# A change to a kernel

A Trainium2 kernel in raw Bass. Each change is traced through the code before it is run; then its result is given, and at the end why.

## The inputs

From the reference program:

~~~python
D_MODEL = 1024
BATCH = 1
SEQ = 512
DEPTH = 1
POOL_WIDTH = D_MODEL // 2
POOL_WINDOWS = (2, 4, 8, 16)
POOL_GROUPS = len(POOL_WINDOWS)
POOL_GROUP_DIM = POOL_WIDTH // POOL_GROUPS
SSM_WIDTH = D_MODEL // 2
SSM_GROUP_DIM = 16
SSM_GROUPS = SSM_WIDTH // SSM_GROUP_DIM
SSM_STATE = 64
N_BRANCHES = 2
IN_WIDTH = POOL_WIDTH + SSM_WIDTH + N_BRANCHES * D_MODEL
MEM_LEN = 256
X_HEADS = 4
X_HEAD_DIM = D_MODEL // X_HEADS
N_EXPERT_GROUPS = 4
EXPERTS_PER_GROUP = 4
N_EXPERTS = N_EXPERT_GROUPS * EXPERTS_PER_GROUP
TOP_K_IN_GROUP = 2
D_EXPERT = 512
RMS_EPS = 1e-6
DT_MIN = 1e-3
DT_MAX = 1e-1
kernel_name = "hybrid_pool_s5_xattn_hmoe"
~~~

The reference program's inputs, by name, type and shape:

~~~text
x: float32 [1, 512, 1024]
mem: float32 [1, 256, 1024]
norm_mix: float32 [1, 1024]
w_in: float32 [1, 1024, 3072]
pool_w: float32 [1, 4, 128, 128]
pool_scale: float32 [1, 512]
ssm_a_re: float32 [1, 32, 64]
ssm_a_im: float32 [1, 32, 64]
ssm_log_dt: float32 [1, 32]
ssm_b_re: float32 [1, 32, 64, 16]
ssm_b_im: float32 [1, 32, 64, 16]
ssm_c_re: float32 [1, 32, 16, 64]
ssm_c_im: float32 [1, 32, 16, 64]
ssm_d: float32 [1, 512]
glu_w: float32 [1, 512, 512]
glu_b: float32 [1, 512]
br_pool: float32 [1, 512, 1024]
br_ssm: float32 [1, 512, 1024]
w_out: float32 [1, 1024, 1024]
norm_x: float32 [1, 1024]
norm_mem: float32 [1, 1024]
x_wq: float32 [1, 1024, 1024]
x_wkv: float32 [1, 1024, 2048]
x_wo: float32 [1, 1024, 1024]
norm_ffn: float32 [1, 1024]
router_g_w: float32 [1, 1024, 4]
router_g_b: float32 [1, 4]
router_e_w: float32 [1, 1024, 4, 4]
router_e_b: float32 [1, 4, 4]
exp_w1: float32 [1, 16, 1024, 512]
exp_w3: float32 [1, 16, 1024, 512]
exp_w2: float32 [1, 16, 512, 1024]
norm_final: float32 [1024]
~~~

## The kernel

This version passes the check below. Parts that the changes do not touch are left out, as marked.

~~~python
import math
from contextlib import ExitStack
import concourse.bass as bass
from concourse import mybir
from concourse.alu_op_type import AluOpType as ALU
P = 128
SEQ, D, MEM = 512, 1024, 256
NT, KD, MT = SEQ // P, D // P, MEM // P
HALF = 512
POOL_G, SSM_G, SSM_C, SSM_N = 4, 32, 16, 64
LCH = 8
NCH = SEQ // LCH
SUP = 8
HEADS, HD = 4, 256
NE, F = 16, 512
CAP = 96
N_OVER = (2 * SEQ) // CAP
N_TILES = NE + N_OVER
SLOTS = N_TILES * CAP
RING = 6
RAW = 3
PADT = 16
EPS = 1e-6
BANKS = 8
def bass_hybrid_decoder_layer(nc: bass.Bass, x, mem, norm_mix, w_in, pool_w, pool_scale, ssm_a_re, ssm_a_im,
# ... lines 26 to 30 left out
    ACT, AX = mybir.ActivationFunctionType, mybir.AxisListType
    ctx = ExitStack()
    with ctx:
        places = {}
        def sb(name, shape, dt=f32):
            places[name] = -(-nc.sbuf_base // 32) * 32
            return ctx.enter_context(nc.sbuf_tensor(name, shape, dt))
        def sem(name):
            return ctx.enter_context(nc.semaphore(name))
# ... lines 40 to 48 left out
        before = sb("before", [P, P])
# ... lines 50 to 58 left out
        def rounded(name, shape):
            return nc.alloc_sbuf_tensor_at(name + "_r", shape, f32r, offset=places[name])
# ... lines 61 to 88 left out
        W = G_lo.rearrange("p (g x s j) -> p g x s j", g=SSM_G, x=2, s=SUP)
# ... lines 90 to 117 left out
        zp = areg[:, 2048:].rearrange("p (k t) -> p k t", k=POOL_G)
# ... lines 119 to 121 left out
        memT, mem_hi, mem_lo = (r.rearrange("p (k t) -> p k t", k=KD) for r in (memreg[:, :], ring_r[5][:, 0:2048], memreg_r[:, :]))
# ... lines 123 to 126 left out
        AR = areg
        def ar(at, n):
            return AR[:, at:at + n]
# ... lines 130 to 159 left out
        zsT = [greg[:, 2048 + 768 * a:2048 + 768 * a + KD * CAP].rearrange("p (k t) -> p k t", k=KD) for a in range(2)]
        silu = [greg[:, 3584 + 384 * a:3584 + 384 * a + 4 * CAP] for a in range(2)]
        hid = [greg[:, 4352 + 384 * a:4352 + 384 * a + 4 * CAP].rearrange("p (k t) -> p k t", k=4) for a in range(2)]
        hid_hi, hid_lo = ([greg_r[:, at_ + 384 * a:at_ + 384 * a + 4 * CAP].rearrange("p (k t) -> p k t", k=4) for a in range(2)]
                          for at_ in (7168, 4352))
        ysb = [greg[0:CAP, 5120 + D * a:5120 + D * (a + 1)] for a in range(2)]
        yg1, yg2 = ([r[:, 2048 * a + c * D:2048 * a + (c + 1) * D] for r in (kvreg, greg) for a in range(2)] for c in range(2))
        bank = [ctx.enter_context(nc.psum_tensor(f"bank{i}", [P, HALF], f32)) for i in range(BANKS)]
        kern_d = nc.dram_tensor("kern_d", [SSM_G, SSM_C, 15 * SSM_C], f32, kind="Internal").ap()
        z_d = nc.dram_tensor("z_d", [SEQ, D], f32, kind="Internal").ap()
        inv_d = nc.dram_tensor("inv_d", [SLOTS, 1], i32, kind="Internal").ap()
        y_d = nc.dram_tensor("y_d", [SLOTS, D], f32, kind="Internal").ap()
# ... lines 172 to 177 left out
        psum_filled, act_drained, dve_drained = sem("psum_filled"), sem("act_drained"), sem("dve_drained")
# ... lines 179 to 186 left out
        mem_rounded, mem_split = sem("mem_rounded"), sem("mem_split")
# ... lines 188 to 198 left out
        xg_used, zs_ready, up_done, gate_done = sem("xg_used"), sem("zs_ready"), sem("up_done"), sem("gate_done")
        w2_hi, w2_lo, hid_exact, hid_rounded = (sem(n) for n in ("w2_hi", "w2_lo", "hid_exact", "hid_rounded"))
        silu_ready, hid_ready, down_done = sem("silu_ready"), sem("hid_ready"), sem("down_done")
# ... lines 202 to 208 left out
        ORDER = []
        def jobs(name, n, engine):
            ORDER.extend((name, i, engine) for i in range(n))
# ... lines 212 to 234 left out
        ROWS = [((0, 1), None), ((2, 3), 0), ((4, 6), 1), ((5,), None), ((7,), 2), ((), 3)]
# ... lines 236 to 257 left out
        AT = {(n, i): k for k, (n, i, _) in enumerate(ORDER)}
# ... lines 259 to 262 left out
        def filled(name, i):
            return AT[name, i] + 1
        def drained(name, i):
            e, n = at[AT[name, i]]
            return (act_drained if e == "act" else dve_drained), n
        def bank_of(name, i):
            return bank[AT[name, i] % BANKS]
        wcol = lambda w, c: w[0, :, HALF * c:HALF * (c + 1)].rearrange("(k p) n -> p k n", p=P)
        FRONT = [("v", wcol(w_in, 1), ("v", 3)), ("z", wcol(w_in, 0), ("zp", 3)),
# ... lines 272 to 281 left out
        NF = len(FRONT)
        CH = {n: i for i, (n, _, _) in enumerate(FRONT)}
        front_loads = [16 * sum(1 for i in range(NF) if i % RAW == s and FRONT[i][0] != "toep") for s in range(RING)]
        def loaded(name):
            c = CH[name]
            if name == "toep":
                return toep_loaded, 16 * LCH
            return slot_loaded[c % RAW], 16 * sum(1 for i in range(c % RAW, c + 1, RAW) if FRONT[i][0] != "toep")
        def chunk(name, k, of=ring):
            return of[CH[name] % RAW][:, 0:(k * D if k == 4 and name != "glu" else k * HALF)].rearrange("p (k n) -> p k n", k=k)
        SPLIT = ["k0", "k1", "v0", "v1", "g0", "g1", "g2", "g3", "bp", "bs", "o0", "o1", "q0", "q1", "w0", "w1"]
        def hi_slot(name):
            return RAW + SPLIT.index(name) % 2
        def parts(name, k):
            return ring_r[hi_slot(name)][:, :].rearrange("p (k n) -> p k n", k=k), chunk(name, k, ring_r)
        def expert_slot(e, c):
            return 3 * e + c
        def expert_chunk(slot, k):
            return ring[slot][:, :].rearrange("p (k n) -> p k n", k=k)
# ... lines 301 to 304 left out
        def _(sp):
            for t in range(NT):
                sp.dma_start(h[:, t, :], x[0, P * t:P * (t + 1), :]).then_inc(x_loaded[t], 16)
            for c, (name, src, _) in enumerate(FRONT):
# ... lines 309 to 329 left out
                sp.dma_start(dst, src).then_inc(slot_loaded[c % RAW], 16)
            def load_expert(e, a, used, order=(0, 1, 2)):
                for c in order:
                    if used:
                        sp.wait_ge(*used[c])
                    s = expert_slot(a, c)
                    src = (w13[c] if c < 2 else w2v)[bass.ds(e, 1)].rearrange("e p k n -> p (e k) n")
                    sp.dma_start(expert_chunk(s, 8 if c < 2 else 4), src).then_inc(slot_loaded[s], 16)
            load_expert(0, 0, [(psum_filled, filled(*job)) for job in (("wo2", 6), ("wo2", 7), ("q", 7))], (2, 0, 1))
            load_expert(1, 1, [(psum_filled, filled("wo2", 7))] * 3)
            with sp.Fori(1, NE // 2) as i:
                for a in range(2):
                    load_expert(2 * i + a, a, [(up_done, 2 * i + a - 1), (gate_done, 2 * i + a - 1),
                                               (down_done, 4 * i + 2 * a - 2)])
            sp.wait_ge(tiles_ready, 1)
            n_over = sp.value_load(tile_i[0:1, N_OVER:N_OVER + 1], min_val=0, max_val=N_OVER)
            with sp.If(n_over > 0):
                with sp.Fori(0, n_over) as k:
                    ex = sp.value_load(tile_i[0:1, bass.ds(k, 1)], min_val=0, max_val=NE - 1)
                    sp.wait_ge(down_done, 2 * NE)
                    sp.wait_ge(o_down, k + 1)
                    for c in range(3):
                        src = (w13[c] if c < 2 else w2v)[bass.ds(ex, 1)].rearrange("e p k n -> p (e k) n")
                        sp.dma_start(expert_chunk(c, 8 if c < 2 else 4), src).then_inc(o_w, 16)
                sp.nop()
            with sp.Else():
# ... lines 356 to 362 left out
        def _(pool):
# ... lines 364 to 381 left out
            pool.dma_start(kern_d.rearrange("g c x -> (g c) x")[:, 0:7 * SSM_C].rearrange("(p r) x -> p r x", p=P),
                           zeros.rearrange("p (r x) -> p r x", r=4)).then_inc(zero_stored, 16)
            pool.dma_start(inv_d.rearrange("(p r) o -> p (r o)", p=CAP), zeros[0:CAP, 0:N_TILES].bitcast(i32)).then_inc(inv_zeroed, 16)
            for gi in range(POOL_G):
                w = 2 << gi
                for c in range(w - 1):
                    pool.memset(cntinv[:, gi, c:c + 1], 1.0 / (c + 1))
                ins = pool.memset(cntinv[:, gi, w - 1:], 1.0 / w)
            ins.then_inc(counts_ready, 1)
            for c in range(2):
                pool.wait_ge(mem_rounded, c + 1)
                pool.tensor_tensor(out=mem_lo[:, 4 * c:4 * c + 4, :], in0=memT[:, 4 * c:4 * c + 4, :], in1=mem_hi[:, 4 * c:4 * c + 4, :],
                                   op=ALU.subtract).then_inc(mem_split, 1)
            for name in ("k0", "k1", "v0", "v1"):
                for c in range(2):
                    half = slice(2048 * c, 2048 * (c + 1))
                    s_ = CH[name] % RAW
                    pool.wait_ge(weight_hi, 2 * SPLIT.index(name) + c + 1)
                    pool.tensor_tensor(out=ring_r[s_][:, half], in0=ring[s_][:, half], in1=ring_r[hi_slot(name)][:, half],
                                       op=ALU.subtract).then_inc(kv_lo, 1)
            pool.wait_ge(psum_filled, filled("mix", 3))
            pool.dma_start(rw[:, :, 0:4], router_g_w[0].rearrange("(k p) n -> p k n", p=P)).then_inc(router_loaded, 16)
            pool.dma_start(rw[:, :, 4:20], router_e_w[0].rearrange("(k p) g n -> p k (g n)", p=P)).then_inc(router_loaded, 16)
            pool.wait_ge(psum_filled, filled("bs", 7))
            pool.dma_start(h, x[0].rearrange("(t p) d -> p t d", p=P)).then_inc(h_loaded, 16)
            pool.wait_ge(ys_ready, 4)
            pool.dma_start(gain_ffn, norm_ffn.partition_broadcast(P).rearrange("p a d -> p (a d)")).then_inc(gains_loaded, 16)
            pool.dma_start(gain_fin, norm_final.partition_broadcast(P)).then_inc(gains_loaded, 16)
            pool.wait_ge(psum_filled, filled("q", 7))
            pool.dma_start(rb[:, 0:4], router_g_b.partition_broadcast(P).rearrange("p a n -> p (a n)")).then_inc(gains_loaded, 16)
# ... lines 412 to 427 left out
            def gather(e, a):
                pool.tensor_copy(idx_one[:, :], idx_first[:, bass.ds(e, 1)] if not isinstance(e, int) else idx_first[:, e:e + 1]).then_inc(idx_ready, 1)
                pool.wait_ge(idx_ready, e + 1)
                pool.sem_inc(pool_tick, 1)
                pool.indirect_dma_start(out=xg[a], out_offset=None, in_=z_d,
                                        in_offset=bass.IndirectOffsetOnAxis(ap=idx_one[:, :], axis=0)).then_inc(gathered[a], 16)
# ... lines 434 to 474 left out
        def _(act):
# ... lines 476 to 480 left out
            def link(ins):
                steps[0] += 1
                ins.then_inc(act_step, 1)
                act.wait_ge(act_step, steps[0])
# ... lines 485 to 492 left out
            for t in range(NT):
                act.wait_ge(x_rstd, t // 2 + 1)
                act.activation(h[:, t, :], h[:, t, :], ACT.Copy, scale=rs_x[:, t:t + 1]).then_inc(x_normed, 1)
            act.dma_start(cload[:, :, 0:64], ssm_c_re[0].rearrange("(t g) c n -> (g c) t n", t=4)).then_inc(ssmb_loaded, 16)
            act.dma_start(cload[:, :, 64:128], ssm_c_im[0].rearrange("(t g) c n -> (g c) t n", t=4)).then_inc(ssmb_loaded, 16)
# ... lines 498 to 504 left out
            def v_drained(lo, hi):
                for m in range(lo, hi):
                    act.wait_ge(psum_filled, filled("v", m))
                    act.activation(vT[:, m, :], bank_of("v", m)[:, :], ACT.Copy).then_inc(act_drained, 1)
            v_drained(0, 2)
            act.wait_ge(psum_filled, filled("cT", 0))
            b = bank_of("cT", 0)
            act.activation(Cy[0:64], b[0:64, :], ACT.Copy)
            act.activation(Cy[64:128], b[64:128, :], ACT.Copy, scale=-1.0)
            act.activation(Cw[0:64], b[64:128, :], ACT.Copy, scale=-1.0)
            act.activation(Cw[64:128], b[0:64, :], ACT.Copy, scale=-1.0).then_inc(act_drained, 1)
            v_drained(2, 4)
            act.wait_ge(mem_loaded, 16)
            for t in range(MT):
                act.activation(msq[:, t, :], mem_tok[:, t, :], ACT.Square, scale=1 / 32, accum_out=ss_m[:, t:t + 1]).then_inc(mem_squared, 1)
            act.wait_ge(mem_squared, MT)
            for m in range(4):
                act.wait_ge(psum_filled, filled("zp", m))
                act.activation(zp[:, m, PADT:], bank_of("zp", m)[:, :], ACT.Copy).then_inc(act_drained, 1)
            def round_weights(name):
                j = SPLIT.index(name)
                act.wait_ge(*loaded(name))
                if j >= 2:
                    act.wait_ge(psum_filled, filled(*FRONT[CH[SPLIT[j - 2]]][2]))
                for c in range(2):
                    half = slice(2048 * c, 2048 * (c + 1))
                    act.activation(ring_r[hi_slot(name)][:, half], ring[CH[name] % RAW][:, half], ACT.Copy).then_inc(weight_hi, 1)
            round_weights("k0")
            for c in range(2):
                act.wait_ge(*drained("memT", 2 + c))
                act.activation(mem_hi[:, 4 * c:4 * c + 4, :], memT[:, 4 * c:4 * c + 4, :], ACT.Copy).then_inc(mem_rounded, 1)
            for q in range(8):
                act.wait_ge(psum_filled, filled("bT", q))
                act.activation(bpow_m[:, 4 * q:4 * q + 4, :], bank_of("bT", q)[:, :].rearrange("p (g m) -> p g m", g=4),
                               ACT.Copy).then_inc(act_drained, 1)
            for q in range(8):
                act.wait_ge(psum_filled, filled("kern", q))
                act.activation(kern_sb[:, 4 * q:4 * q + 4, :], bank_of("kern", q)[0:SSM_C, :].rearrange("p (g m) -> p g m", g=4),
                               ACT.Copy).then_inc(act_drained, 1)
            act.wait_ge(*drained("kern", 7))
            act.dma_start(kern_d[:, :, 7 * SSM_C:].rearrange("g c x -> c g x"), kern_sb).then_inc(kern_stored, 16)
            round_weights("k1")
            act.wait_ge(pool_diff, POOL_G)
            for l in range(LCH):
                act.wait_ge(psum_filled, filled("vl", l))
                act.activation(vj[:, :, LCH - 1 - l, :], bank_of("vl", l)[0:NCH, :].rearrange("p (g c) -> p g c", g=SSM_G),
                               ACT.Copy).then_inc(act_drained, 1)
            act.wait_ge(kern_stored, 16)
            for q in range(4):
                act.wait_ge(psum_filled, filled("vch", q))
                act.activation(vch[:, 8 * q:8 * q + 8, :], bank_of("vch", q)[:, :].rearrange("p (g q) -> p g q", g=8),
                               ACT.Copy).then_inc(act_drained, 1)
            for q in range(4):
                act.wait_ge(psum_filled, filled("st", q))
# ... lines 559 to 561 left out
                act.activation(hin[0:64, gs, 1, :], b[64:128], ACT.Copy, scale=-1.0)
                act.activation(hin[64:128, gs, 1, :], b[0:64], ACT.Copy).then_inc(act_drained, 1)
            act.wait_ge(cols_loaded, 80)
            for g_ in range(4):
                act.wait_ge(psum_filled, filled("mix", g_))
                act.activation(ypT[:, g_, :], bank_of("mix", g_)[:, :], ACT.Copy, scale=pscale[:, g_:g_ + 1]).then_inc(act_drained, 1)
            for m in range(4):
                if m == 2:
                    round_weights("v0")
                act.wait_ge(psum_filled, filled("kk", m))
                act.activation(kT[:, 2 * m:2 * m + 2, :], bank_of("kk", m)[:, :].rearrange("p (k m) -> p k m", k=2),
                               ACT.Copy).then_inc(act_drained, 1)
            round_weights("v1")
            for n in range(4):
# ... lines 576 to 578 left out
                act.activation(vm[:, n % 2, HALF * (n // 2):HALF * (n // 2 + 1)], bank_of("vv", n)[:, :],
                               ACT.Copy).then_inc(act_drained, 1)
            for k in range(KD):
                act.activation(u_hi[:, k, :], uT[:, k, :], ACT.Copy).then_inc(u_rounded, 1)
            round_weights("g1")
            def gates(lo, hi):
                for m in range(lo, hi):
                    act.wait_ge(psum_filled, filled("gate", m))
                    act.activation(gT[:, m, :], bank_of("gate", m)[:, :], ACT.Sigmoid).then_inc(act_drained, 1)
            gates(0, 6)
            round_weights("g2")
            gates(6, 8)
            for m in range(4):
                act.wait_ge(*drained("yT", m))
                act.activation(ygT[:, m, :], vT[:, m, :], ACT.Gelu_apprx_tanh).then_inc(gelu_ready, 1)
            for m in range(4):
                act.activation(yp_hi[:, m, :], ypT[:, m, :], ACT.Copy).then_inc(yp_rounded, 1)
            for m in range(4):
                act.wait_ge(psum_filled, filled("glu", m))
                act.activation(vT[:, m, :], bank_of("glu", m)[:, :], ACT.Sigmoid, bias=glub[:, m:m + 1]).then_inc(act_drained, 1)
            for m in range(4):
                act.wait_ge(ys_ready, m + 1)
                act.activation(ys_hi[:, m, :], ysT[:, m, :], ACT.Copy).then_inc(ys_rounded, 1)
            gates(8, 10)
            round_weights("g3")
# ... lines 604 to 608 left out
            for m in range(KD):
                act.wait_ge(mg_exact, m + 1)
                act.activation(mg_hi[:, m, :], gT[:, m, :], ACT.Copy).then_inc(mg_rounded, 1)
            round_weights("o1")
            def round_hn(t):
                for n in range(2):
                    act.wait_ge(*drained("hT", 2 * t + n))
                    act.activation(hn_hi[:, 4 * n:4 * n + 4, P * t:P * (t + 1)], hnT[:, 4 * n:4 * n + 4, P * t:P * (t + 1)],
                                   ACT.Copy).then_inc(hn_rounded, 1)
            for t in range(NT):
                act.wait_ge(*drained("wo1", 2 * t + 1))
# ... lines 620 to 627 left out
            for m in range(8):
                act.wait_ge(psum_filled, filled("q", m))
                act.activation(qT[:, m, :], bank_of("q", m)[:, :], ACT.Copy).then_inc(act_drained, 1)
                if m == 5:
                    round_weights("w0")
            def probs(hd):
                for n in range(2):
                    act.wait_ge(neg_max, 2 * hd + n + 1)
                    if hd >= 2 and n == 0:
                        act.wait_ge(psum_filled, filled("pT", 2 * hd - 3))
                    b = bank_of("sc", 2 * hd + n)[:, :].rearrange("p (t m) -> p t m", t=2)
                    for s in range(2):
                        t = 2 * n + s
                        ins = act.activation(prob[:, hd % 2, t, :], b[:, s, :], ACT.Exp, scale=HD ** -0.5,
                                             bias=nmax[:, 4 * hd + t:4 * hd + t + 1], accum_out=esum[:, 4 * hd + t:4 * hd + t + 1])
                    ins.then_inc(act_drained, 1)
            def round_o(hd):
                for n in range(2):
                    act.wait_ge(*drained("pv", 2 * hd + n))
                    act.activation(o_hi[:, 2 * hd + n, :], oT[:, 2 * hd + n, :], ACT.Copy).then_inc(o_rounded, 1)
            for hd in range(HEADS + 1):
                if hd < HEADS:
                    probs(hd)
                if hd >= 1:
                    for n in range(2):
                        act.wait_ge(psum_filled, filled("pT", 2 * (hd - 1) + n))
                        act.activation(probT[:, (hd - 1) % 2, n, :], bank_of("pT", 2 * (hd - 1) + n)[:, :], ACT.Copy).then_inc(act_drained, 1)
                if hd == 0:
                    round_weights("w1")
# ... lines 657 to 659 left out
            def z_transposed(t):
                for n in range(2):
                    act.wait_ge(psum_filled, filled("zT", 2 * t + n))
                    act.activation(zT[:, 4 * n:4 * n + 4, P * t:P * (t + 1)],
                                   bank_of("zT", 2 * t + n)[:, :].rearrange("p (k t) -> p k t", k=4), ACT.Copy).then_inc(act_drained, 1)
            for t in range(NT):
                act.wait_ge(*drained("wo2", 2 * t + 1))
# ... lines 667 to 679 left out
            def expert(e, a, i, n_st):
                act.wait_ge(slot_loaded[expert_slot(a, 2)], front_loads[expert_slot(a, 2)] + 16 * i + 16)
                if not isinstance(e, int) or e > 0:
                    act.wait_ge(down_done, 2 * e)
                for c in range(2):
                    half = slice(2048 * c, 2048 * (c + 1))
                    act.activation(ureg_r[:, half], ring[expert_slot(a, 2)][:, half], ACT.Copy).then_inc(w2_hi, 1)
                act.wait_ge(up_done, e + 1)
                act.wait_ge(hid_ready, e + 1)
                act.activation(silu[a], bank[2 + 4 * a][:, 0:4 * CAP], ACT.Silu).then_inc(silu_ready, 1)
                act.wait_ge(down_done, 2 * e + 2)
                if n_st is not None:
                    act.wait_ge(y_stored[a], n_st)
                act.activation(ysb[a][:, HALF:D], bank[5][0:CAP, :], ACT.Copy).then_inc(y_act, 1)
                act.wait_ge(y_act, e + 2)
                act.wait_ge(y_dve, e + 2)
                act.dma_start(y_d[bass.ds(e * CAP, CAP), :], ysb[a]).then_inc(y_stored[a], 16)
# ... lines 697 to 705 left out
            with act.If(n_over > 0):
                act.wait_ge(rows_filled, 32)
                with act.Fori(0, n_over) as k:
                    act.wait_ge(o_up, k + 1)
                    act.activation(silu[0], bank[2][:, 0:4 * CAP], ACT.Silu).then_inc(o_silu, 1)
                    act.wait_ge(o_y, k + 1)
                    act.dma_start(y_d[bass.ds((k + NE) * CAP, CAP), :], ysb[0]).then_inc(o_stored, 16)
# ... lines 713 to 723 left out
        def _(dve):
            V = nc.vector
            steps = [0]
            def link(ins):
                steps[0] += 1
                ins.then_inc(dve_step, 1)
                dve.wait_ge(dve_step, steps[0])
            def tt(o_, a, b, op):
                return V.tensor_tensor(out=o_, in0=a, in1=b, op=op)
            def ts(o_, a, s1, op0, s2=None, op1=None):
                if op1 is None:
                    return V.tensor_scalar(o_, a, s1, None, op0)
                return V.tensor_scalar(o_, a, s1, s2, op0, op1)
# ... lines 737 to 754 left out
            def transposed(name, i, dst, gain):
                dve.wait_ge(psum_filled, filled(name, i))
                tt(dst, bank_of(name, i)[:, :].rearrange("p (k t) -> p k t", k=4), gain.unsqueeze(2).to_broadcast([P, 4, P]),
                   ALU.mult).then_inc(dve_drained, 1)
# ... lines 759 to 762 left out
            TWO_PI = 2 * math.pi
# ... lines 764 to 766 left out
            MAGIC = 1.5 * 2.0 ** 23
# ... lines 768 to 799 left out
            LR, LI, FR, FI = (lamL[:, n, :] for n in range(4))
            over_c = lambda a: a.unsqueeze(2).to_broadcast([P, SSM_G, SSM_C])
            dve.wait_ge(ssmb_loaded, 64)
            def swapped(dst, src):
                link(ts(dst[0:64], src[64:128], -1.0, ALU.mult))
                link(V.tensor_copy(dst[64:128], src[0:64]))
# ... lines 806 to 831 left out
            def scaled(dst, a, b, lo, n):
                four = [P, SSM_G, n, SSM_C]
                bc = lambda v: gc(v).unsqueeze(2).to_broadcast(four)
                pr, pi = (pw[:, lo:lo + n, x_, :].rearrange("p k g -> p g k").unsqueeze(3).to_broadcast(four) for x_ in range(2))
                tmp = gtmp_k[:, :, 0:n, :]
                link(tt(dst, bc(a), pr, ALU.mult))
                link(tt(tmp, bc(b), pi, ALU.mult))
                return tt(dst, dst, tmp, ALU.add)
# ... lines 840 to 869 left out
            def lo_of(lo, exact, hi):
                return tt(lo, exact, hi, ALU.subtract)
            def weights_lo(name):
                j = SPLIT.index(name)
                for c in range(2):
                    half = slice(2048 * c, 2048 * (c + 1))
                    s_ = CH[name] % RAW
                    dve.wait_ge(weight_hi, 2 * j + c + 1)
                    lo_of(ring_r[s_][:, half], ring[s_][:, half], ring_r[hi_slot(name)][:, half]).then_inc(weight_lo, 1)
# ... lines 879 to 881 left out
            S = stmp[:, 1024:1536].rearrange("p (g x s) -> p g x s", g=SSM_G, x=2)
# ... lines 883 to 960 left out
            def normed(t):
                dve.wait_ge(h_squared, t + 1)
                rstd(rs_h[:, t:t + 1], ss_h[:, t:t + 1])
                ts(xn[:, t, :], h[:, t, :], rs_h[:, t:t + 1], ALU.mult).then_inc(h_normed, 1)
            def h_transposed(t):
                for n in range(2):
                    transposed("hT", 2 * t + n, hnT[:, 4 * n:4 * n + 4, P * t:P * (t + 1)], gain_x[:, 4 * n:4 * n + 4])
            def residual(name, i):
                dve.wait_ge(psum_filled, filled(name, i))
                hs = h[:, i // 2, HALF * (i % 2):HALF * (i % 2 + 1)]
                tt(hs, hs, bank_of(name, i)[:, :], ALU.add).then_inc(dve_drained, 1)
            def hn_remainder(t):
                for n in range(2):
                    at_ = (slice(None), slice(4 * n, 4 * n + 4), slice(P * t, P * (t + 1)))
                    dve.wait_ge(hn_rounded, 2 * t + n + 1)
                    lo_of(hn_lo[at_], hnT[at_], hn_hi[at_]).then_inc(hn_split, 1)
# ... lines 977 to 991 left out
            def maxima(hd):
                for n in range(2):
                    dve.wait_ge(psum_filled, filled("sc", 2 * hd + n))
                    at_ = 4 * hd + 2 * n
                    link(V.tensor_reduce(out=rmax[:, at_:at_ + 2], in_=bank_of("sc", 2 * hd + n)[:, :].rearrange("p (t m) -> p t m", t=2),
                                         axis=AX.X, op=ALU.max))
                    ts(nmax[:, at_:at_ + 2], rmax[:, at_:at_ + 2], -HD ** -0.5, ALU.mult).then_inc(neg_max, 1)
            def divide(hd):
                for n in range(2):
                    dve.wait_ge(*drained("sc", 2 * hd + n))
                    at_ = 4 * hd + 2 * n
                    link(V.reciprocal(rsum[:, at_:at_ + 2], esum[:, at_:at_ + 2]))
                    for s in range(2):
                        t = 2 * n + s
                        ins = ts(prob[:, hd % 2, t, :], prob[:, hd % 2, t, :], rsum[:, at_ + s:at_ + s + 1], ALU.mult)
                    ins.then_inc(prob_ready, 1)
            maxima(0)
            def o_remainder(hd):
                for n in range(2):
                    dve.wait_ge(o_rounded, 2 * hd + n + 1)
                    lo_of(o_lo[:, 2 * hd + n, :], oT[:, 2 * hd + n, :], o_hi[:, 2 * hd + n, :]).then_inc(o_split, 1)
            for hd in range(HEADS + 1):
# ... lines 1014 to 1021 left out
                if hd >= 1:
                    for n in range(2):
                        dve.wait_ge(psum_filled, filled("pv", 2 * (hd - 1) + n))
                        V.tensor_copy(oT[:, 2 * (hd - 1) + n, :], bank_of("pv", 2 * (hd - 1) + n)[:, :]).then_inc(dve_drained, 1)
            o_remainder(HEADS - 2)
            o_remainder(HEADS - 1)
            dve.wait_ge(gains_loaded, 64)
            def logits_of(t):
                dve.wait_ge(psum_filled, filled("route", t))
                tt(logits[:, t, :], bank_of("route", t)[:, 0:20], rb, ALU.add).then_inc(dve_drained, 1)
            for t in range(NT):
                for n in range(2):
# ... lines 1034 to 1050 left out
            def first_max(mask, top, src, t_a, t_b):
                link(V.tensor_reduce(out=top, in_=src, axis=AX.X, op=ALU.max))
                link(tt(t_a, src, t4(top), ALU.is_equal))
                link(tt(t_a, t_a, n4(desc), ALU.mult))
                link(V.tensor_reduce(out=t_b, in_=t_a, axis=AX.X, op=ALU.max))
                link(tt(mask, t_a, t4(t_b), ALU.is_equal))
            gmask, esel, top1, top2, e2 = q4[2], q4[3], q4[4], q4[5], q4[6]
            first_max(gmask, r4[3], lg, q4[7], r4[4])
            tt(q4[1], lg, t4(r4[3]), ALU.subtract).then_inc(g_shift, 1)
            le4 = le.rearrange("p t (g e) -> p t g e", g=4)
            link(tt(e64[0].rearrange("p t (g e) -> p t g e", g=4), le4, gmask.unsqueeze(3).to_broadcast([P, NT, 4, 4]), ALU.mult))
# ... lines 1062 to 1067 left out
            first_max(top2, r4[6], e2, q4[7], r4[4])
            tt(r4[2], r4[6], r4[5], ALU.subtract).then_inc(e_shift, 1)
            for n, tm in ((1, top1), (2, top2)):
                link(tt(e64[n].rearrange("p t (g e) -> p t g e", g=4), gmask.unsqueeze(3).to_broadcast([P, NT, 4, 4]),
# ... lines 1072 to 1105 left out
            dve.wait_ge(psum_filled, filled("index", 0))
            V.tensor_copy(idx_first[:, :], bank_of("index", 0)[0:CAP, 0:NE]).then_inc(dve_drained, 1)
            dve.wait_ge(*drained("index", 0))
            dve.sem_inc(first_ready, 1)
# ... lines 1110 to 1136 left out
            def rows_transposed(e, a):
                dve.wait_ge(xg_used, e + 1)
                V.tensor_copy(zsT[a][:, 0:4, :], bank[0][:, 0:4 * CAP].rearrange("p (k t) -> p k t", k=4))
                V.tensor_copy(zsT[a][:, 4:8, :], bank[1][:, 0:4 * CAP].rearrange("p (k t) -> p k t", k=4)).then_inc(zs_ready, 1)
            def expert(e, a):
                for c in range(2):
                    half = slice(2048 * c, 2048 * (c + 1))
                    s_ = expert_slot(a, 2)
                    dve.wait_ge(w2_hi, 2 * e + c + 1)
                    lo_of(ring_r[s_][:, half], ring[s_][:, half], ureg_r[:, half]).then_inc(w2_lo, 1)
                dve.wait_ge(silu_ready, e + 3)
                dve.wait_ge(gate_done, e + 1)
                tt(hid[a].rearrange("p k t -> p (k t)"), silu[a], bank[3 + 4 * a][:, 0:4 * CAP], ALU.mult).then_inc(hid_exact, 1)
                dve.wait_ge(hid_exact, e + 1)
                V.tensor_copy(hid_hi[a], hid[a]).then_inc(hid_rounded, 1)
                dve.wait_ge(hid_rounded, e + 1)
                lo_of(hid_lo[a], hid[a], hid_hi[a]).then_inc(hid_ready, 1)
            def left(e, a, n_st):
                dve.wait_ge(down_done, 2 * e + 1)
                if n_st is not None:
                    dve.wait_ge(y_stored[a], n_st)
                V.tensor_copy(ysb[a][:, 0:HALF], bank[4][0:CAP, :]).then_inc(y_dve, 1)
            rows_transposed(0, 0)
            expert(0, 0)
            rows_transposed(1, 1)
            left(0, 0, None)
# ... lines 1163 to 1177 left out
            with dve.If(n_over > 0):
                with dve.Fori(0, n_over) as k:
                    dve.wait_ge(o_xT, k + 1)
                    V.tensor_copy(zsT[0][:, 0:4, :], bank[0][:, 0:4 * CAP].rearrange("p (k t) -> p k t", k=4))
                    V.tensor_copy(zsT[0][:, 4:8, :], bank[1][:, 0:4 * CAP].rearrange("p (k t) -> p k t", k=4)).then_inc(o_zs, 1)
                    dve.wait_ge(o_silu, k + 1)
                    dve.wait_ge(o_gate, k + 1)
                    tt(hid[0].rearrange("p k t -> p (k t)"), silu[0], bank[3][:, 0:4 * CAP], ALU.mult).then_inc(o_hid, 1)
                    dve.wait_ge(o_down, k + 2)
                    dve.wait_ge(y_stored[0], 8 * NE)
                    V.tensor_copy(ysb[0][:, 0:HALF], bank[4][0:CAP, :])
                    V.tensor_copy(ysb[0][:, HALF:D], bank[5][0:CAP, :]).then_inc(o_y, 1)
                dve.nop()
            with dve.Else():
# ... lines 1192 to 1203 left out
        def _(pe):
            def claim(name, i):
                n = AT[name, i]
                assert ORDER[n][:2] == (name, i) and n == claimed[0]
                claimed[0] += 1
                if n >= BANKS:
                    pe.wait_ge(*drained(*ORDER[n - BANKS][:2]))
                return bank[n % BANKS]
            claimed = [0]
            def mm(o_, l_, r_, first, last):
                return nc.tensor.matmul(o_, lhsT=l_, rhs=r_, start=first, stop=last)
            def tr(o_, i_, p=P):
                return nc.tensor.transpose(o_, i_, ident[0:p, 0:p])
            def rows_to_columns(name, src, t):
                for n in range(2):
                    b = claim(name, 2 * t + n)
                    for k in range(4):
                        ins = tr(b[:, P * k:P * (k + 1)], src[:, t, P * (4 * n + k):P * (4 * n + k + 1)])
                    ins.then_inc(psum_filled, 1)
            def project(name, i, w, m, act_in, nk=KD):
                b = claim(name, i)
                for k in range(nk):
                    ins = mm(b[:, :], w[:, k, P * m:P * (m + 1)], act_in[:, k, :], k == 0, k == nk - 1)
                ins.then_inc(psum_filled, 1)
            def three(o_, l_, r_, at_l, at_r, first, last):
                mm(o_, l_[0][at_l], r_[0][at_r], first, False)
                mm(o_, l_[0][at_l], r_[1][at_r], False, False)
                return mm(o_, l_[1][at_l], r_[0][at_r], False, last)
            def project_split(name, i, w, m, act_in, nk=KD):
                b = claim(name, i)
                for k in range(nk):
                    ins = three(b[:, :], w, act_in, (slice(None), k, slice(P * m, P * (m + 1))), (slice(None), k), k == 0, k == nk - 1)
                ins.then_inc(psum_filled, 1)
            def weights_split(name):
                j = SPLIT.index(name)
                if j < 4:
                    pe.wait_ge(kv_lo, 2 * j + 2)
                else:
                    pe.wait_ge(weight_lo, 2 * j - 6)
# ... lines 1243 to 1328 left out
            for q in range(8):
# ... lines 1330 to 1334 left out
                ins.then_inc(psum_filled, 1)
            def gates(lo, hi):
                for m in range(lo, hi):
                    if m % 4 == 0:
                        weights_split(f"g{m // 4}")
                    project_split("gate", m, parts(f"g{m // 4}", 8), m % 4, (u_hi, u_lo))
# ... lines 1341 to 1363 left out
            def by_rows(name, i, src, w):
                t, n = i // 2, i % 2
                if t == 0:
                    weights_split(w[n])
                b = claim(name, i)
                for k in range(KD):
                    ins = three(b[:, :], src, parts(w[n], 8), (slice(None), k, slice(P * t, P * (t + 1))), (slice(None), k), k == 0, k == KD - 1)
                ins.then_inc(psum_filled, 1)
# ... lines 1372 to 1409 left out
            def route(t):
                b = claim("route", t)
                pe.wait_ge(*drained("zT", 2 * t + 1))
                for k in range(KD):
                    ins = mm(b[:, 0:20], zT[:, k, P * t:P * (t + 1)], rw[:, k, :], k == 0, k == KD - 1)
                ins.then_inc(psum_filled, 1)
# ... lines 1416 to 1431 left out
            mm(b[:, 0:64], ones[:, :], m_cum[:, 0:64], False, True)
            mm(b[:, 64:80], ones[:, :], m_cum[:, 64:80], True, True).then_inc(psum_filled, 1)
            pe.wait_ge(at_rank_ready, 1)
            b = claim("index", 0)
# ... lines 1436 to 1438 left out
            ins.then_inc(psum_filled, 1)
            pe.wait_ge(*drained("rank", 0))
            pe.wait_ge(*drained("index", 0))
            def transposes(e, a, n_g):
                pe.wait_ge(gathered[a], n_g)
                pe.wait_ge(zs_ready, e + 1)
                for k in range(KD):
                    ins = tr(bank[k // 4][:, CAP * (k % 4):CAP * (k % 4 + 1)], xg[a][:, P * k:P * (k + 1)], CAP)
                ins.then_inc(xg_used, 1)
            def up(a, s, b_, n_w, done):
                pe.wait_ge(slot_loaded[s], n_w)
                w = expert_chunk(s, 8)
                for m in range(4):
                    for k in range(KD):
                        ins = mm(b_[:, CAP * m:CAP * (m + 1)], w[:, k, P * m:P * (m + 1)], zsT[a][:, k, :], k == 0, k == KD - 1)
                ins.then_inc(done, 1)
            def expert(e, a, i, n_next):
                s0, s1, s2 = (expert_slot(a, c) for c in range(3))
                pe.wait_ge(zs_ready, e + 2)
                pe.wait_ge(silu_ready, e + 1)
                up(a, s0, bank[2 + 4 * a], front_loads[s0] + 16 * i + 16, up_done)
                pe.wait_ge(hid_ready, e + 1)
                up(a, s1, bank[3 + 4 * a], front_loads[s1] + 16 * i + 16, gate_done)
                if n_next is not None:
                    transposes(e + 1, 1 - a, n_next)
                pe.wait_ge(w2_lo, 2 * e + 2)
                pe.wait_ge(hid_ready, e + 3)
                w = [r.rearrange("p (k n) -> p k n", k=4) for r in (ureg_r[:, :], ring_r[s2][:, :])]
                for n, drained_by in ((0, y_dve), (1, y_act)):
                    pe.wait_ge(drained_by, e + 1)
                    for k in range(4):
                        ins = three(bank[4 + n][0:CAP, :], (hid_hi[a], hid_lo[a]), w, (slice(None), k),
                                    (slice(None), k, slice(HALF * n, HALF * (n + 1))), k == 0, k == 3)
                    ins.then_inc(down_done, 1)
# ... lines 1473 to 1484 left out
            with pe.If(n_over > 0):
                with pe.Fori(0, n_over) as k:
# ... lines 1487 to 1492 left out
                    for c, done in ((0, o_up), (1, o_gate)):
                        w = expert_chunk(c, 8)
                        for m in range(4):
                            for kk in range(KD):
                                ins = mm(bank[2 + c][:, CAP * m:CAP * (m + 1)], w[:, kk, P * m:P * (m + 1)], zsT[0][:, kk, :], kk == 0, kk == KD - 1)
                        ins.then_inc(done, 1)
                    pe.wait_ge(o_hid, k + 1)
                    w = expert_chunk(2, 4)
# ... lines 1501 to 1508 left out
_INS = ['x', 'mem', 'norm_mix', 'w_in', 'pool_w', 'pool_scale', 'ssm_a_re', 'ssm_a_im', 'ssm_log_dt', 'ssm_b_re', 'ssm_b_im', 'ssm_c_re', 'ssm_c_im', 'ssm_d', 'glu_w', 'glu_b', 'br_pool', 'br_ssm', 'w_out', 'norm_x', 'norm_mem', 'x_wq', 'x_wkv', 'x_wo', 'norm_ffn', 'router_g_w', 'router_g_b', 'router_e_w', 'router_e_b', 'exp_w1', 'exp_w3', 'exp_w2', 'norm_final']
_OUTS = [((1, SEQ, D), 'float32')]
def kernel(**inputs):
# ... lines 1512 to 1517 left out
    for name in _INS:
        a = _np.ascontiguousarray(inputs[name])
        arrays[f"in_{name}_dram"] = a
        args.append(nc.dram_tensor(f"in_{name}_dram", a.shape, _mybir.dt.from_np(a.dtype), kind="ExternalInput").ap())
    for i, (shape, dtype) in enumerate(_OUTS):
        dt = _mybir.dt.from_np(_np.dtype(dtype))
        args.append(nc.dram_tensor(f"out_{i}_dram", shape, dt, kind="ExternalOutput").ap())
# ... lines 1525 to 1528 left out
~~~

## The check

Each version is built for the chip and then run in the instruction-level simulator with its race detector on. The run must end, and the outputs must be finite and agree with the reference within bounds. A version can fail by a data race, a semaphore race, a deadlock, NaN or inf, wrong values, a read of memory that it has not written, or a refusal by the build. The simulator fills memory that was never written with NaN and refuses most reads of bytes that still belong to an earlier tile. The race detector takes semaphore waits and drains, with what follows from them, as order. Queue order serves between TensorE's matmuls and transposes, except in the row-tile case below; on another engine it does not order a compute instruction's write after an earlier compute instruction's read, whatever the distance. It also counts as data races, when nothing orders them, two engines on one PSUM bank and 32-partition quadrant, reads included; two matmuls from different row tiles of one tiling mode into one bank and quadrant; and two Pool instructions in which different Q7 cores both read or both write the same 16 partitions, the cores being counted from each operand's start partition. A wait on an engine's compute instruction covers its earlier compute instructions. Most reads of SBUF or PSUM bytes last written under another tensor's name are refused, padding included.

## Change 1, to the kernel above

~~~diff
--- before.py
+++ after.py
@@ -339,7 +339,7 @@
             load_expert(1, 1, [(psum_filled, filled("wo2", 7))] * 3)
             with sp.Fori(1, NE // 2) as i:
                 for a in range(2):
-                    load_expert(2 * i + a, a, [(up_done, 2 * i + a - 1), (gate_done, 2 * i + a - 1),
+                    load_expert(2 * i + a, a, [(up_done, 2 * i + a - 1), (gate_done, 4 * i + 2 * a - 2),
                                                (down_done, 4 * i + 2 * a - 2)])
             sp.wait_ge(tiles_ready, 1)
             n_over = sp.value_load(tile_i[0:1, N_OVER:N_OVER + 1], min_val=0, max_val=N_OVER)
@@ -388,17 +388,21 @@
                     pool.memset(cntinv[:, gi, c:c + 1], 1.0 / (c + 1))
                 ins = pool.memset(cntinv[:, gi, w - 1:], 1.0 / w)
             ins.then_inc(counts_ready, 1)
-            for c in range(2):
-                pool.wait_ge(mem_rounded, c + 1)
-                pool.tensor_tensor(out=mem_lo[:, 4 * c:4 * c + 4, :], in0=memT[:, 4 * c:4 * c + 4, :], in1=mem_hi[:, 4 * c:4 * c + 4, :],
-                                   op=ALU.subtract).then_inc(mem_split, 1)
-            for name in ("k0", "k1", "v0", "v1"):
+            def kv_weights_lo(name):
                 for c in range(2):
                     half = slice(2048 * c, 2048 * (c + 1))
                     s_ = CH[name] % RAW
                     pool.wait_ge(weight_hi, 2 * SPLIT.index(name) + c + 1)
                     pool.tensor_tensor(out=ring_r[s_][:, half], in0=ring[s_][:, half], in1=ring_r[hi_slot(name)][:, half],
                                        op=ALU.subtract).then_inc(kv_lo, 1)
+            kv_weights_lo("k0")
+            kv_weights_lo("k1")
+            for c in range(2):
+                pool.wait_ge(mem_rounded, c + 1)
+                pool.tensor_tensor(out=mem_lo[:, 4 * c:4 * c + 4, :], in0=memT[:, 4 * c:4 * c + 4, :], in1=mem_hi[:, 4 * c:4 * c + 4, :],
+                                   op=ALU.subtract).then_inc(mem_split, 1)
+            kv_weights_lo("v0")
+            kv_weights_lo("v1")
             pool.wait_ge(psum_filled, filled("mix", 3))
             pool.dma_start(rw[:, :, 0:4], router_g_w[0].rearrange("(k p) n -> p k n", p=P)).then_inc(router_loaded, 16)
             pool.dma_start(rw[:, :, 4:20], router_e_w[0].rearrange("(k p) g n -> p k (g n)", p=P)).then_inc(router_loaded, 16)
@@ -518,9 +522,6 @@
             for t in range(MT):
                 act.activation(msq[:, t, :], mem_tok[:, t, :], ACT.Square, scale=1 / 32, accum_out=ss_m[:, t:t + 1]).then_inc(mem_squared, 1)
             act.wait_ge(mem_squared, MT)
-            for m in range(4):
-                act.wait_ge(psum_filled, filled("zp", m))
-                act.activation(zp[:, m, PADT:], bank_of("zp", m)[:, :], ACT.Copy).then_inc(act_drained, 1)
             def round_weights(name):
                 j = SPLIT.index(name)
                 act.wait_ge(*loaded(name))
@@ -530,6 +531,11 @@
                     half = slice(2048 * c, 2048 * (c + 1))
                     act.activation(ring_r[hi_slot(name)][:, half], ring[CH[name] % RAW][:, half], ACT.Copy).then_inc(weight_hi, 1)
             round_weights("k0")
+            for m in range(4):
+                if m == 2:
+                    round_weights("k1")
+                act.wait_ge(psum_filled, filled("zp", m))
+                act.activation(zp[:, m, PADT:], bank_of("zp", m)[:, :], ACT.Copy).then_inc(act_drained, 1)
             for c in range(2):
                 act.wait_ge(*drained("memT", 2 + c))
                 act.activation(mem_hi[:, 4 * c:4 * c + 4, :], memT[:, 4 * c:4 * c + 4, :], ACT.Copy).then_inc(mem_rounded, 1)
@@ -543,7 +549,6 @@
                                ACT.Copy).then_inc(act_drained, 1)
             act.wait_ge(*drained("kern", 7))
             act.dma_start(kern_d[:, :, 7 * SSM_C:].rearrange("g c x -> c g x"), kern_sb).then_inc(kern_stored, 16)
-            round_weights("k1")
             act.wait_ge(pool_diff, POOL_G)
             for l in range(LCH):
                 act.wait_ge(psum_filled, filled("vl", l))
@@ -585,12 +590,13 @@
                 for m in range(lo, hi):
                     act.wait_ge(psum_filled, filled("gate", m))
                     act.activation(gT[:, m, :], bank_of("gate", m)[:, :], ACT.Sigmoid).then_inc(act_drained, 1)
-            gates(0, 6)
-            round_weights("g2")
-            gates(6, 8)
+            gates(0, 5)
             for m in range(4):
                 act.wait_ge(*drained("yT", m))
                 act.activation(ygT[:, m, :], vT[:, m, :], ACT.Gelu_apprx_tanh).then_inc(gelu_ready, 1)
+            gates(5, 6)
+            round_weights("g2")
+            gates(6, 8)
             for m in range(4):
                 act.activation(yp_hi[:, m, :], ypT[:, m, :], ACT.Copy).then_inc(yp_rounded, 1)
             for m in range(4):
@@ -1145,12 +1151,15 @@
                     dve.wait_ge(w2_hi, 2 * e + c + 1)
                     lo_of(ring_r[s_][:, half], ring[s_][:, half], ureg_r[:, half]).then_inc(w2_lo, 1)
                 dve.wait_ge(silu_ready, e + 3)
-                dve.wait_ge(gate_done, e + 1)
-                tt(hid[a].rearrange("p k t -> p (k t)"), silu[a], bank[3 + 4 * a][:, 0:4 * CAP], ALU.mult).then_inc(hid_exact, 1)
-                dve.wait_ge(hid_exact, e + 1)
-                V.tensor_copy(hid_hi[a], hid[a]).then_inc(hid_rounded, 1)
-                dve.wait_ge(hid_rounded, e + 1)
-                lo_of(hid_lo[a], hid[a], hid_hi[a]).then_inc(hid_ready, 1)
+                for c, (k0, k1) in enumerate(((0, 3), (3, 4))):
+                    dve.wait_ge(gate_done, 2 * e + c + 1)
+                    part = slice(k0 * CAP, k1 * CAP)
+                    tt(hid[a][:, k0:k1, :].rearrange("p k t -> p (k t)"), silu[a][:, part], bank[3 + 4 * a][:, part], ALU.mult).then_inc(hid_exact, 1)
+                    dve.wait_ge(hid_exact, 2 * e + c + 1)
+                    V.tensor_copy(hid_hi[a][:, k0:k1, :], hid[a][:, k0:k1, :]).then_inc(hid_rounded, 1)
+                    dve.wait_ge(hid_rounded, 2 * e + c + 1)
+                    ins = lo_of(hid_lo[a][:, k0:k1, :], hid[a][:, k0:k1, :], hid_hi[a][:, k0:k1, :])
+                ins.then_inc(hid_ready, 1)
             def left(e, a, n_st):
                 dve.wait_ge(down_done, 2 * e + 1)
                 if n_st is not None:
@@ -1445,20 +1454,21 @@
                 for k in range(KD):
                     ins = tr(bank[k // 4][:, CAP * (k % 4):CAP * (k % 4 + 1)], xg[a][:, P * k:P * (k + 1)], CAP)
                 ins.then_inc(xg_used, 1)
-            def up(a, s, b_, n_w, done):
+            def up(a, s, b_, n_w, done, parts_):
                 pe.wait_ge(slot_loaded[s], n_w)
                 w = expert_chunk(s, 8)
                 for m in range(4):
                     for k in range(KD):
                         ins = mm(b_[:, CAP * m:CAP * (m + 1)], w[:, k, P * m:P * (m + 1)], zsT[a][:, k, :], k == 0, k == KD - 1)
-                ins.then_inc(done, 1)
+                    if m + 1 in parts_:
+                        ins.then_inc(done, 1)
             def expert(e, a, i, n_next):
                 s0, s1, s2 = (expert_slot(a, c) for c in range(3))
                 pe.wait_ge(zs_ready, e + 2)
                 pe.wait_ge(silu_ready, e + 1)
-                up(a, s0, bank[2 + 4 * a], front_loads[s0] + 16 * i + 16, up_done)
+                up(a, s0, bank[2 + 4 * a], front_loads[s0] + 16 * i + 16, up_done, (4,))
                 pe.wait_ge(hid_ready, e + 1)
-                up(a, s1, bank[3 + 4 * a], front_loads[s1] + 16 * i + 16, gate_done)
+                up(a, s1, bank[3 + 4 * a], front_loads[s1] + 16 * i + 16, gate_done, (3, 4))
                 if n_next is not None:
                     transposes(e + 1, 1 - a, n_next)
                 pe.wait_ge(w2_lo, 2 * e + 2)
~~~

### Trace

1. The hunks in order.
- SP: the wait on `gate_done` in `load_expert` goes from `2*i+a-1` to `4*i+2*a-2`; it guards ring slot `expert_slot(a, 1)`.
- Pool: the order becomes k0, k1, `mem_lo`, v0, v1; touches `weight_hi`, `kv_lo`, `mem_rounded`, `mem_split`, `ring`, `ring_r`.
- ACT: the `zp` drain loop moves after `round_weights("k0")`, and `round_weights("k1")` moves inside it at `m == 2`; touches `ring_r[3]`, `ring_r[4]`, `weight_hi`, `act_drained`.
- ACT: the gelu loop moves ahead of `gates(5, 6)` and `round_weights("g2")`; touches `vT`, `ygT`, `gelu_ready`.
- DVE `expert`: the `hid` chain is split into k 0:3 and k 3:4; touches `gate_done`, `hid_exact`, `hid_rounded`, `hid_ready`, `bank[3 + 4*a]`.
- PE `up`: `parts_` chooses the increments; `up_done` gets one after m=3, `gate_done` gets one after m=2 and one after m=3.

2. Counts of `gate_done`. The loop increments `if m + 1 in parts_`, so with `(3, 4)` expert e raises it to 2e+1 after m=2 and to 2e+2 after m=3. SP loads expert e = 2i+a once expert e-2 has released the slot, which needs 2(e-2)+2 = 2e-2 = 4i+2a-2.
- i=1, a=0: e=2, wait 2, the end of expert 0.
- i=1, a=1: wait 4, the end of expert 1.
- i=4, a=0: e=8, wait 14, the end of expert 6.
- i=7, a=1: e=15, wait 28, the end of expert 13.
The slot reload stays behind all gate matmuls. `up_done` with `(4,)` still counts one per expert, so `act.wait_ge(up_done, e + 1)` and SP's `2*i+a-1` hold. The overflow loop uses `o_gate`, which is not changed.

3. DVE's own counters. `hid_exact` and `hid_rounded` now rise twice per expert and are waited at `2*e+c+1`: 1 and 2 for e=0, 15 and 16 for e=7, 31 and 32 for e=15. Each wait follows its own increment on the same engine. `hid_ready` is attached only to the last `lo_of`, once per expert, and the check says a wait on a compute instruction covers the engine's earlier compute instructions, so the PE waits `e + 1` and `e + 3` keep their meaning. The two parts of `hid`, `hid_hi` and `hid_lo` are disjoint: columns 0:288 and 288:384. Each `tt` has one PSUM input, which is legal. This part is consistent.

4. Does the first DVE part read a bank that TensorE is still writing? Take e=0, a=0, so `bank[3]`, a `[P, HALF]` fp32 tensor of 2 KiB per partition, which is one bank.
- PE writes `b_[:, CAP*m:CAP*(m+1)]`: m=0 columns 0:96, m=1 96:192, m=2 192:288, m=3 288:384, all 128 partitions, all four quadrants.
- After the eighth matmul of m=2, `gate_done` becomes 1.
- PE goes straight on to the eight matmuls of m=3; no wait stands inside the `for m` loop.
- DVE, c=0: `dve.wait_ge(gate_done, 2*e + c + 1)` passes at 1, then `tt(..., bank[3 + 4*a][:, part], ALU.mult)` reads columns 0:288 of all 128 partitions.
The m=3 matmuls follow the increment that releases this read, so the wait does not put them before it.

5. Can another wait order the pair? DVE's earlier waits in `expert` are `w2_hi` at `2e+c+1` and `silu_ready` at `e + 3`.
- `w2_hi` comes from ACT after `slot_loaded` and `down_done >= 2*e`, which concerns expert e-1.
- `silu_ready` comes after `up_done >= e+1` and `hid_ready >= e+1`. `up_done` is the last matmul of the first `up` into `bank[2 + 4*a]`, issued before any gate matmul of expert e.
- In the other direction, PE would have to wait for the c=0 `tt` before m=3. Its next waits, `gathered`, `zs_ready`, `w2_lo` and `hid_ready >= e+3`, all come after the m=3 matmuls in its stream.
So the DVE read of columns 0:288 and the PE writes of columns 288:384 are unordered, on one bank and the same quadrants. The Trainium skill, "PSUM — Partial Sum Buffer", states that a different address in the same bank and quadrant still collides, and that the guard must go by bank and quadrant, not by address. The check counts two engines on one bank and quadrant as a data race, reads included. The pair exists for every expert: bank 3 for even e, bank 7 for odd e. The starting matmul of m=3 clears only the written-bits, not the data in 0:288, so the values are not the fault; the conflict is.

6. Pool order. `weight_hi` is waited at 1, 2 (k0), 3, 4 (k1), 5 to 8 (v0, v1), and ACT still rounds in the order k0, k1, v0, v1. `kv_lo` rises in the same order, so `pe.wait_ge(kv_lo, 2*j + 2)` is unchanged in meaning. `mem_split` now comes after k1's remainder; ACT rounds k1 before `mem_hi`, so Pool's waits follow ACT's order and no cycle forms between these two.

7. Early rounding of k0 and k1. `hi_slot("k0")` = 3+0 = 3 and `hi_slot("k1")` = 3+1 = 4. With j = 0 and 1 the `j >= 2` wait is skipped, so each waits only on `loaded(name)`.
- Is there a cycle, with `loaded("k1")` placed before the drains of zp 2 and 3? SP's load of k1 waits for the earlier user of its raw slot. A claim waits on the drain of the job 8 places earlier, so PE can run up to 8 jobs past zp 2 without that drain. The rest of `FRONT`, the `ORDER` list and SP's waits are left out, so the position of that user cannot be fixed from the printed lines.
- Is `ring[4]` still in use that early? The printed aliases show `mem_hi` in `ring_r[5]`, a different slot; other aliases of slot 4 are left out.
No fault follows from what is printed here.

8. `act_drained` order. The zp drains still come after v and cT and before bT; the instructions they pass over increment `weight_hi` only. The removed block's waits on `filled("zp", m)` move with it. In the gate section the drains still run gate 0 to 7 in order, and gelu increments `gelu_ready`, so `drained()` counts are intact.

9. Gelu ahead of gate 5 and `round_weights("g2")`. ACT now waits on `drained("yT", m)` before draining gate 5 and before rounding g2. A cycle needs a yT job to stand behind `weights_split("g2")` or behind a claim on gate 5's bank. In the passing code ACT drained only gates 0 to 7 before the yT waits; the PE order around yT is left out, so this stays open as a possibility only. `ygT` and `vT` keep their writer-reader waits, and the glu sigmoid into `vT` still follows the gelu reads with its `filled("glu", m)` wait.

10. Weighing. The semaphore counts of steps 2, 3, 6 and 8 close. Steps 7 and 9 leave a deadlock or an early overwrite possible in the front part, earlier in the run, but nothing printed shows one. The bank conflict of steps 4 and 5 is present on every schedule, from expert 0 on `bank[3]`: the c=0 `tt` against the m=3 gate matmuls, with no wait between them. The forecast is failure by a data race, a PSUM bank conflict between VectorE and TensorE.

Verdict before the run: it fails with a data race (chance of passing: 4 in 100).

### Result

The version failed with a data race.

~~~text
PsumBankConflict: PSUM bank conflict (core 0): DVE READ(bank3) and the earlier PE WRITE(bank3) both use PSUM bank 3, partitions 0-31, and nothing orders them: the earlier instruction is PE instruction #2127 and engine DVE is only synchronized with PE instructions through #2119.
Prior Instruction I-5042 :  PE Matmult out=[dt.float32@bank3_set+288:[[512, 128], [1, 96]]] in=[dt.float32@greg_set+2720:[[8192, 128], [1, 96]], dt.float32@slot1_set+3968:[[4096, 128], [1, 128]]] start_tensor_calc=False stop_tensor_calc=True tile_size=(128, 128) tile_position=(0, 0)  update:S[gate_done]++1
Current Instruction I-2366 : DVE TensorTensor wait:S[gate_done]>=1 out=[dt.float32@greg_set+4352:[[8192, 128], [1, 288]]] in=[dt.float32@greg_set+3584:[[8192, 128], [1, 288]], dt.float32@bank3_set:[[512, 128], [1, 288]]] op=AluOpType.mult  update:S[hid_exact]++1
~~~

## Trying a fix

Steps 4 and 5: PE #2127 is the last m=3 matmul, bank3+288; DVE's 288-column read is synchronized through #2119, m=2. A repair must put m=3 in another bank. `bank[2 + 4 * a]` has columns 384:480 free, provided PE first waits for ACT's silu read.

~~~diff
--- before.py
+++ after.py
@@ -1155,5 +1155,6 @@
                     dve.wait_ge(gate_done, 2 * e + c + 1)
                     part = slice(k0 * CAP, k1 * CAP)
-                    tt(hid[a][:, k0:k1, :].rearrange("p k t -> p (k t)"), silu[a][:, part], bank[3 + 4 * a][:, part], ALU.mult).then_inc(hid_exact, 1)
+                    gate = bank[3 + 4 * a][:, part] if c == 0 else bank[2 + 4 * a][:, 4 * CAP:5 * CAP]
+                    tt(hid[a][:, k0:k1, :].rearrange("p k t -> p (k t)"), silu[a][:, part], gate, ALU.mult).then_inc(hid_exact, 1)
                     dve.wait_ge(hid_exact, 2 * e + c + 1)
                     V.tensor_copy(hid_hi[a][:, k0:k1, :], hid[a][:, k0:k1, :]).then_inc(hid_rounded, 1)
@@ -1455,10 +1456,14 @@
                     ins = tr(bank[k // 4][:, CAP * (k % 4):CAP * (k % 4 + 1)], xg[a][:, P * k:P * (k + 1)], CAP)
                 ins.then_inc(xg_used, 1)
-            def up(a, s, b_, n_w, done, parts_):
+            def up(a, s, b_, n_w, done, parts_, n_silu=None):
                 pe.wait_ge(slot_loaded[s], n_w)
                 w = expert_chunk(s, 8)
                 for m in range(4):
+                    o_ = b_[:, CAP * m:CAP * (m + 1)]
+                    if m == 3 and n_silu is not None:
+                        pe.wait_ge(silu_ready, n_silu)
+                        o_ = bank[2 + 4 * a][:, 4 * CAP:5 * CAP]
                     for k in range(KD):
-                        ins = mm(b_[:, CAP * m:CAP * (m + 1)], w[:, k, P * m:P * (m + 1)], zsT[a][:, k, :], k == 0, k == KD - 1)
+                        ins = mm(o_, w[:, k, P * m:P * (m + 1)], zsT[a][:, k, :], k == 0, k == KD - 1)
                     if m + 1 in parts_:
                         ins.then_inc(done, 1)
@@ -1469,5 +1474,5 @@
                 up(a, s0, bank[2 + 4 * a], front_loads[s0] + 16 * i + 16, up_done, (4,))
                 pe.wait_ge(hid_ready, e + 1)
-                up(a, s1, bank[3 + 4 * a], front_loads[s1] + 16 * i + 16, gate_done, (3, 4))
+                up(a, s1, bank[3 + 4 * a], front_loads[s1] + 16 * i + 16, gate_done, (3, 4), e + 3)
                 if n_next is not None:
                     transposes(e + 1, 1 - a, n_next)
~~~

The first DVE part and the m=3 matmuls now use different banks. `silu_ready >= e + 3` orders ACT's read before m=3; `hid_ready >= e + 3` orders DVE's second read before that bank's reuse. The new PE wait could deadlock, but silu of e needs only `up_done` of e and work of earlier experts. Left-out lines, likely including tail waits, and the moved front parts remain a risk; a pass is expected. Chance of passing: 84 in 100.

The patched version passed the check.

The run confirms that order, counts and values hold with m=3 in `bank[2 + 4 * a]`; the patched version was not run on a chip. The patch cures the fault and keeps the early read; it gives up m=3's freedom to start before Silu. "Needs only `up_done` of e and work of earlier experts" is false: ACT also waits on `slot_loaded` for expert e's own weights. "A repair must put m=3 in another bank" is false too: making the first DVE part wait for the increment after m=3 would also order the pair, but it would give up the early read. The forecast's tail waits were a guess at left-out lines.

## Why change 1 failed

The rule is that two engines on one bank and 32-partition quadrant must be ordered even on disjoint columns. It comes from the check's text and the Trainium skill, "PSUM — Partial Sum Buffer". Before the change, the single increment of `gate_done` followed m=3, so the read came after every write.

A chip would be harmed whenever this read overlaps the m=3 matmuls in time (not run): for such an overlap that page reports a `PSUM_COLLISION` error, status 1004, and mostly wrong data for colliding readers.

The trace in hindsight. Steps 4 and 5 decided it, with the real cause.

Step 7 has one false count: "PE can run up to 8 jobs past zp 2". `claim` waits on the drain of `ORDER[n - BANKS]`, so the eighth job after zp 2 blocks and the number is 7.

Step 9 is too narrow in "A cycle needs": DVE's `weights_lo("g2")` also waits on `weight_hi`, so a DVE drain of a yT job queued behind it would close a cycle as well. The DVE order there is left out.

Steps 7 and 9 rested on left-out lines (`FRONT`, `ORDER`, the PE order around yT, the aliases of slot 4) and stayed open. The patched version keeps those reorderings unchanged, so in the simulator they cause neither a deadlock nor a reported race. The trace named no second fault, and the runs showed none.

To carry over. When a matmul sequence gains an early semaphore increment so that another engine can start reading PSUM, check which bank and quadrant the remaining matmuls write. Disjoint columns of the same bank and quadrant still conflict unless a wait orders the two engines.
